# A change to a kernel

A Trainium2 kernel in raw Bass. Each change is traced through the code before it is run; then its result is given, and at the end why.

## The inputs

From the reference program:

~~~python
D_MODEL = 1024
BATCH = 1
SEQ = 256
DEPTH = 1
GRID_W = 64
CTX_LEN = 256
N_MIXERS = 2
N_CONV_LAYERS = (DEPTH + N_MIXERS - 1) // N_MIXERS
N_DELTA_LAYERS = DEPTH // N_MIXERS
CONV_WIDTH = 31
DN_HEADS = 8
DN_HEAD_DIM = D_MODEL // DN_HEADS
DN_SHORT_CONV = 5
DN_CHUNK = 64
N_DIRS = 2
DN_QKV = 3 * D_MODEL
DN_IN = 4 * D_MODEL + 2 * N_DIRS * DN_HEADS
FFN_HIDDEN = 4 * D_MODEL
EPS = 1e-6
DEPTH_2 = 2
BLOCK_Q = 128
MLA_HEADS = 6
MLA_Q_LORA = 384
MLA_KV_LORA = 256
MLA_NOPE = 64
MLA_ROPE = 32
MLA_V = 64
ROPE_THETA = 10000.0
DSA_HEADS = 5
DSA_DIM = 64
IDX_HEADS = 8
IDX_DIM = 64
DSA_TOPK = 256
SB_HEADS = 5
SB_DIM = 64
REL_BUCKETS = 32
REL_MAX_DIST = 128
D_FF = -(-8 * D_MODEL // (3 * 256)) * 256
PLE_DIM = 256
MIX_WIDTH = MLA_HEADS * MLA_V + DSA_HEADS * DSA_DIM + SB_HEADS * SB_DIM
D_IN = sum(IN_SPLITS)
_drawn_inputs = setup_inputs
def setup_inputs(seed=0):
    out = dict(first_inputs(seed))
    for name, value in second_inputs(seed + 1).items():
        if name != "x":
            out[name + "_2"] = value
    return out
def setup_inputs(seed=0):
    import zlib
    import numpy as np
    out = dict(_drawn_inputs(seed))
    spreads = {}
    factors = {'norm1_g': 5.307,
     'norm2_g': 3.363,
     'conv_b_pw1': 5.529,
     'conv_b_dw': 3.539,
     'conv_ln_g': 4.745,
     'conv_ln_b': 5.328,
     'conv_b_pw2': 4.036,
     'mla_q_norm_2': 7.229,
     'mla_kv_norm_2': 3.897,
     'ple_norm_2': 4.545}
    for name, (base, spread) in spreads.items():
        noise = np.random.default_rng([zlib.crc32(name.encode()), seed]).standard_normal(out[name].shape)
        drawn = base * np.exp(spread * noise) if base else spread * noise
        out[name] = __import__('jax').numpy.asarray(drawn.astype(out[name].dtype))
    for name, factor in factors.items():
        out[name] = (out[name] * factor).astype(out[name].dtype)
    return out
~~~

## The kernel

This version passes the check below. Parts that the changes do not touch are left out, as marked.

~~~python
from contextlib import ExitStack
import numpy as np
import concourse.bass as bass
from concourse import mybir
F32 = mybir.dt.float32
F32R = mybir.dt.float32r
BF16 = mybir.dt.bfloat16
ALU = mybir.AluOpType
ACT = mybir.ActivationFunctionType
AX = mybir.AxisListType
P = 128
D = 1024
KT = D // P
SEQ = 256
NB = SEQ // P
EPS = 1e-6
LAYERS = 2
SEG = 64
SEGS = SEQ // SEG
TAPS = 31
HALO = TAPS // 2
PADDED = SEG + 2 * HALO
FFN1 = 4 * D
MLP_CHUNK = 512
MLP_CHUNKS = FFN1 // MLP_CHUNK
HM, NOPE, ROPE, VD = 6, 64, 32, 64
HALF = ROPE // 2
QK = NOPE + ROPE
QL, KVL = 384, 256
HD = 5
HI = 8
HS = 5
DH = 64
TOPK = 64
BUCKETS, MAX_DIST = 32, 128
DFF = 2816
FF_CHUNK = 256
FF_CHUNKS = DFF // FF_CHUNK
PLE = 256
SLOT = 2048
RAW_SLOTS = 4
SPLIT_SLOTS = 3
LOOKAHEAD = SPLIT_SLOTS - 1
NEG = -1.0e30
TAKEN = -3.0e38
IDX_COLS = HI * DH + DH + HI
MLA_COLS = QL + KVL + ROPE
DSA_COLS = (HD + 2) * DH
SV = HS * DH
SB_COLS = 2 * (HS - 1) * DH
SV_COLS = SV + 2 * DH
UQ_COLS = HM * QK
UKV_COLS = HM * (NOPE + VD)
# ... lines 54 to 56 left out
def plan_units():
    units = []
    def add(stage, n, kts, cols, split=True):
        k0 = 0
        for i, k in enumerate(kts):
            units.append(dict(stage=stage, n=n, part=i, k0=k0, kts=k, cols=cols, split=split))
            k0 += k
# ... lines 64 to 93 left out
    at, split, landed = 0, 0, [0] * RAW_SLOTS
# ... lines 95 to 105 left out
UNITS, STREAM = plan_units()
SPLIT = [u for u in UNITS if u["split"]]
def units_of(stage, n=0):
    return [u for u in UNITS if u["stage"] == stage and u["n"] == n]
def last_of(stage, n=0):
    return units_of(stage, n)[-1]
C_ID, C_TRI, C_OPEN, C_CAUSAL, C_STRICT = (i * P for i in range(5))
C_COS = C_STRICT + P
C_SIN = C_COS + NB * HALF
C_HOT = C_SIN + NB * HALF
HOT = 3 * P
C_END = C_HOT + HOT
POOL_TILES = (0, 1, 2)
DVE_GROUPS = ((3, 4), (5, 6))
PE_TILE = 7
ROWS = ("b_mod1", "b_mod0", "b_mod2", "b_mod3", "b_mod4", "b_mod5", "norm1_g", "b_pw2")
PRODUCTS = 2
GATES = 4
DIAGONALS = 16
LOW_ROW = 32
V_C, V_BPW1, V_BDW, V_LNG, V_LNB, V_DW = 0, 8, 24, 32, 40, 48
V_END = V_DW + KT * TAPS
def build(nc, stream, x, p_t, vectors, rows, rel, consts, out):
    ctx = ExitStack()
    with ctx:
        def sb(name, shape, dt=F32):
            return ctx.enter_context(nc.sbuf_tensor(name, shape, dt))
        def sem(name):
            return ctx.enter_context(nc.semaphore(name))
        raw = sb("raw", [P, RAW_SLOTS, SLOT])
# ... lines 136 to 139 left out
        gh = sb("gh", [P, 5, SEQ], F32R)
# ... lines 141 to 165 left out
        ident = table[:, C_ID:C_ID + P]
# ... lines 167 to 170 left out
        ps = ctx.enter_context(nc.psum_tensor("ps", [P, 8, 512], F32))
        def carve(table, start=0):
            views, at = {}, start
            for name, size in table:
                views[name] = scratch[:, at:at + size]
                at += size
            assert at <= 16512, at
            return views
        one = carve([("upad", KT * SEGS * PADDED), ("sig", GATES * SEQ), ("cv", KT * SEQ), ("rs", SEQ), ("sq", KT * SEQ), ("csb", KT * P), ("shift", D),
                     ("g1", D), ("g2", D), ("vec", V_END), ("ones", P), ("rbb", HD * P)])
        upad = one["upad"].rearrange("p (f s t) -> p f s t", f=KT, s=SEGS)
        sig = one["sig"].rearrange("p (b t) -> p b t", b=GATES)
        cv = one["cv"].rearrange("p (f t) -> p f t", f=KT)
        sq = one["sq"].rearrange("p (f t) -> p f t", f=KT)
        csb = one["csb"].rearrange("p (k m) -> p k m", k=KT)
        vec = one["vec"]
        rows_raw = one["cv"][0:LOW_ROW + len(ROWS), KT * SEQ - D:]
        brows = gh[0:LOW_ROW + len(ROWS)].rearrange("p k m -> p (k m)")[:, 0:D]
        pick = gl[0:LOW_ROW + len(ROWS)].rearrange("p k m -> p (k m)")[:, 0:len(ROWS) * P].rearrange("p (i m) -> p i m", i=len(ROWS))
        dw = vec[:, V_DW:V_END].rearrange("p (f k) -> p f k", f=KT)
        hid1 = one["sq"][:, 0:NB * MLP_CHUNK].rearrange("p (b c) -> p b c", b=NB)
        taps = one["sq"][:, 0:PRODUCTS * len(POOL_TILES) * SEQ].rearrange("p (i f t) -> p i f t", i=PRODUCTS, f=len(POOL_TILES))
        diagonals = xs[:].rearrange("p b (i m) -> p (b i) m", m=P)
        rbb = one["rbb"][0:BUCKETS + 1, :].rearrange("p (h m) -> p h m", h=HD)
        rb = one["cv"][0:BUCKETS + 1, 0:HD]
        hot = one["cv"][0:BUCKETS + 1, 512:512 + HOT]
# ... lines 197 to 225 left out
        three = carve([("pp", NB * D), ("sg", NB * D), ("hid", NB * FF_CHUNK), ("silu", NB * FF_CHUNK), ("pT", 2 * SEQ)])
        pp = three["pp"].rearrange("p (b c) -> p b c", b=NB)
        sg = three["sg"].rearrange("p (b c) -> p b c", b=NB)
        hid2 = three["hid"].rearrange("p (b c) -> p b c", b=NB)
        silu2 = three["silu"].rearrange("p (b c) -> p b c", b=NB)
        pT = three["pT"].rearrange("p (t q) -> p t q", t=2)
        skew = nc.dram_tensor("skew", (HD, P * 3 * P), F32, kind="Internal").ap()
        landed = [sem(f"landed{i}") for i in range(RAW_SLOTS)]
        names = """used hi_done lo_done in_consts in_vec in_x in_rows in_rel in_gain in_lora in_p in_skew out_skew
        masks_done init_p silu_c csb_done relb_ps toep_done relb_done mod_evac gain_row gain_ps mod_mid scaled
        pick_done sumsq var_done rstd_done h_ready xs_mid xs_ready xT_ps xh_ready xl_ready sig_done glu_done
        tap_ready tap_added diag_ready diag_used conv_first tile_done tile_biased conv_step mean_ps cent_done
        sq_done var_ps deviation ln_scale ln_done silu_done yh_done yl_done pw2_ps res_step w1_ps relu_done
        hid_done hidT_ps gh_done gl_done mlp_ps iqT_done ikd_done iw_done ikT_ps ikT_done isc_ps relu_i isc_step
        topk_step sel_done lora_sq lora_var lora_rstd cn_done kr_done cnT_ps dsa_evac q7_done kv_done sb_evac
        sv_evac rope_t rope_done kf_done qkT_ps qT_done kT_done m_sc m_max m_nm m_exp m_inv m_pT_ps m_pT m_o
        mix_m s_z s_abs c4_evac s_e s_ln s_sp s_zs s_w s_o mix_s d_sc d_b d_s d_nm d_exp d_inv d_pT_ps d_pT d_o
        mix_d wo_ps gu_ps silu_g hid_g dn_ps ph_done pl_done proj_ps proj_evac0 proj_evac1 gate_ps sig_g gmul
        outs""".split()
        S = {n: sem(n) for n in names}
        block = ctx.enter_context(nc.Block())
        def product(eng, stage, n=0):
            eng.wait_ge(S["used"], last_of(stage, n)["index"] + 1)
        def block_product(eng, first, value, b, stage, n=0):
            if b == 0:
                eng.wait_ge(S[first], value)
            else:
                product(eng, stage, n)
        EMBED_AT = 4
        SB_GROUPS = ((slice(0, 3), slice(5, 8)), (slice(3, 5), slice(0, 2)))
        MOD_BANK = [0, 2, 0, 2, 4, 2]
        NORMS = 3 + 3 * LAYERS + 1
        LAST = NORMS - 1
        def nval(n, b):
            return 2 * n + b + 1
        def deferred(n):
            return 3 < n < LAST and n % 3 != 0
        def hval(n, b):
            return 2 * (n - 1) + b + 1
        def xsval(n, b):
            return 2 * (n if n < 2 else n - 1) + b + 1
        def tval(t, b):
            return 2 * t + b + 1
        def norm_of(t):
            return t if t < 2 else 3 + 3 * ((t - 2) // 4) + (0, None, 1, 2)[(t - 2) % 4]
        def before_T(t):
            if t == 0:
                return None
            if t == 1:
                return last_of("pw2")
            layer, k = (t - 2) // 4, (t - 2) % 4
            if k == 0:
                return last_of("w1", MLP_CHUNKS - 1) if layer == 0 else last_of(("gate", layer - 1))
            return (None, last_of(("sv", layer)), last_of(("wo", layer)), last_of(("gu", layer), FF_CHUNKS - 1))[k]
        GAIN_ROWS = ["norm1_g", "norm2_g", "final_g"] + [f"{k}{l}" for l in range(LAYERS) for k in ("attn", "ffn", "ple")] + ["final"]
        @block.sync
        def _(sp):
            def weights(units):
                for u in units:
                    if u["index"] >= RAW_SLOTS:
                        old = UNITS[u["index"] - RAW_SLOTS]
                        if old["split"]:
                            sp.wait_ge(S["lo_done"], old["s"] + 1)
                        else:
                            sp.wait_ge(S["used"], old["index"] + 1)
                    n = u["kts"] * u["cols"]
                    src = stream[u["offset"]:u["offset"] + P * n].rearrange("(p n) -> p n", p=P)
                    sp.dma_start(raw[:, u["slot"], 0:n], src).then_inc(landed[u["slot"]], 16)
            def row(dst, name, s):
                sp.dma_start(dst, rows[name].partition_broadcast(P)).then_inc(S[s], 16)
            def gain_row(n):
                if n >= 2:
                    sp.wait_ge(S["xs_ready"] if n - 2 != 2 else S["h_ready"],
                               xsval(n - 2, 1) if n - 2 != 2 else hval(3, 1))
                row(gain[:, n % 2, :], GAIN_ROWS[n], "in_gain")
            def lora_row(layer):
                if layer:
                    sp.wait_ge(S["cn_done"], 4 * layer)
                row(lora_gain[:], f"lora{layer}", "in_lora")
            sp.dma_start(vec, vectors).then_inc(S["in_vec"], 16)
            weights(UNITS[0:1])
            sp.dma_start(rows_raw, rows["stack"]).then_inc(S["in_rows"], 16)
# ... lines 308 to 313 left out
            weights(UNITS[2:first + 4])
            sp.wait_ge(S["toep_done"], 1)
            sp.dma_start(skew.rearrange("h (p d) -> p h d", p=P), toep).then_inc(S["out_skew"], 16)
            weights(UNITS[first + 4:first + 6])
            sp.wait_ge(S["out_skew"], 16)
            for slot, head in enumerate(ORDER5):
                src = skew[head, P - 1:P - 1 + P * (3 * P - 1)].rearrange("(p d) -> p d", p=P)[:, 0:2 * P]
                sp.dma_start(bias[:, slot, :], src).then_inc(S["in_skew"], 16)
            first += 6
            at = units_of(("mod", 2), 0)[0]["index"]
# ... lines 324 to 351 left out
        def _(act):
            fed = [0]
            def feed(unit, ahead=LOOKAHEAD):
                while fed[0] < min(unit["s"] + 1 + ahead, len(SPLIT)):
                    u = SPLIT[fed[0]]
                    act.wait_ge(landed[u["slot"]], u["landed"])
                    if u["s"] >= SPLIT_SLOTS:
                        act.wait_ge(S["used"], SPLIT[u["s"] - SPLIT_SLOTS]["index"] + 1)
                    n = u["kts"] * u["cols"]
                    nc.scalar.activation(hi[:, u["s"] % SPLIT_SLOTS, 0:n], raw[:, u["slot"], 0:n],
                                         ACT.Copy).then_inc(S["hi_done"], 1)
                    fed[0] += 1
            def squares(n):
                for b in range(NB):
                    if n:
                        act.wait_ge(S["h_ready"], hval(n, b))
                    else:
                        act.wait_ge(S["in_x"], 16)
                        act.wait_ge(S["init_p"], 2)
                    k = 2 * (n % 2) + b
                    dump = sg if deferred(n) else xs
                    nc.scalar.activation(dump[:, b, :], h[:, b, :], ACT.Square,
                                         accum_out=ss[:, k:k + 1]).then_inc(S["sumsq"], 1)
            def high_T(t):
                if before_T(t):
                    act.wait_ge(S["used"], before_T(t)["index"] + 1)
                for b in range(NB):
                    bank = 4 + 2 * b
                    act.wait_ge(S["xT_ps"], tval(t, b))
                    nc.scalar.activation(xh[:, :, b * P:(b + 1) * P],
                                         ps[:, bank:bank + 2, :].rearrange("p a (k m) -> p (a k) m", k=4),
                                         ACT.Copy).then_inc(S["xh_ready"], 1)
            act.wait_ge(S["in_vec"], 16)
            nc.scalar.activation(vec[:, V_C:V_C + KT], vec[:, V_C:V_C + KT], ACT.Silu).then_inc(S["silu_c"], 1)
            squares(0)
            act.wait_ge(S["gain_ps"], 1)
            nc.scalar.activation(gain[:, 0, :], ps[:, 4:6, :].rearrange("p a c -> p (a c)"), ACT.Copy).then_inc(S["gain_row"], 1)
            feed(units_of("pw1", 0)[0], 1)
            high_T(0)
            feed(units_of("pw1", 0)[0])
            act.wait_ge(S["relb_ps"], 1)
            nc.scalar.activation(toep.rearrange("p h d -> p (h d)"),
                                 ps[:, 0:4, :].rearrange("p a c -> p (a c)")[:, 0:HD * HOT], ACT.Copy).then_inc(S["toep_done"], 1)
            def tap_products(k):
                made = k - 1
                if k and made >= PRODUCTS:
                    act.wait_ge(S["tap_added"], made - PRODUCTS + 1)
                for i, f in enumerate(POOL_TILES):
                    src = upad[:, f, :, k:k + SEG]
                    dst = taps[:, made % PRODUCTS, i, :] if k else cv[:, f, :]
                    bias_ = vec[:, V_BDW + f:V_BDW + f + 1] if k == 0 else 0.0
                    ins = nc.scalar.activation(dst.rearrange("p (s t) -> p s t", s=SEGS), src, ACT.Identity,
                                               scale=dw[:, f, k:k + 1], bias=bias_)
                    ins.then_inc(S["tap_ready"] if k else S["conv_first"], 1)
            def diagonal(k):
                if k == 0:
                    act.wait_ge(S["xT_ps"], 2)
                if k >= DIAGONALS:
                    act.wait_ge(S["diag_used"], k - DIAGONALS + 1)
                nc.scalar.activation(diagonals[:, k % DIAGONALS, :], ident, ACT.Copy,
                                     scale=dw[:, PE_TILE, k:k + 1]).then_inc(S["diag_ready"], 1)
            def mod_copy(dst, v):
                product(act, ("mod", v), 3)
                nc.scalar.activation(dst, ps[:, MOD_BANK[v]:MOD_BANK[v] + 2, :].rearrange("p a c -> p (a c)"),
                                     ACT.Copy).then_inc(S["mod_evac"], 1)
            done = 0
            for f in range(KT):
# ... lines 419 to 422 left out
                nc.scalar.activation(sig[:, f % GATES, :], ps[:, 4 + f % 4, SEQ:2 * SEQ], ACT.Sigmoid,
                                     bias=vec[:, V_BPW1 + KT + f:V_BPW1 + KT + f + 1]).then_inc(S["sig_done"], 1)
                if f >= POOL_TILES[-1]:
                    if f == POOL_TILES[-1]:
# ... lines 427 to 442 left out
            nc.scalar.activation(cv[:, PE_TILE, :], ps[:, 5, 0:SEQ], ACT.Identity,
                                 bias=vec[:, V_BDW + PE_TILE:V_BDW + PE_TILE + 1]).then_inc(S["tile_biased"], 1)
            for i in range(2):
                act.wait_ge(S["cent_done"], i + 1)
# ... lines 447 to 449 left out
            act.wait_ge(S["var_ps"], 1)
            nc.scalar.activation(one["rs"], ps[:, 7, 0:SEQ], ACT.Sqrt, bias=epsilon[:]).then_inc(S["deviation"], 1)
            feed(units_of("pw2")[0], 1)
            act.wait_ge(S["used"], last_of("pw1", KT - 1)["index"] + 1)
            for i in range(KT // 2):
                act.wait_ge(S["ln_done"], i + 1)
                for f in (2 * i, 2 * i + 1):
                    nc.scalar.activation(sq[:, f, :], cv[:, f, :], ACT.Silu, scale=vec[:, V_LNG + f:V_LNG + f + 1],
                                         bias=vec[:, V_LNB + f:V_LNB + f + 1]).then_inc(S["silu_done"], 1)
                act.wait_ge(S["silu_done"], 2 * (i + 1))
                pair = slice(2 * i, 2 * i + 2)
                nc.scalar.activation(xh[:, pair, :], sq[:, pair, :], ACT.Copy).then_inc(S["yh_done"], 1)
                if i == 0:
                    mod_copy(one["g2"], 5)
# ... lines 464 to 467 left out
            for j in range(MLP_CHUNKS):
# ... lines 469 to 476 left out
                if j:
                    feed(last_of("w2", j - 1))
                    act.wait_ge(S["used"], last_of("w2", j - 1)["index"] + 1)
                for b in range(NB):
                    act.wait_ge(S["hidT_ps"], 2 * j + b + 1)
                    nc.scalar.activation(gh[:, 0:4, b * P:(b + 1) * P], ps[:, 6 + b, :].rearrange("p (k m) -> p k m", k=4),
                                         ACT.Copy).then_inc(S["gh_done"], 1)
            feed(last_of("w2", MLP_CHUNKS - 1))
            squares(2)
            ghv = 2 * MLP_CHUNKS
            for layer in range(LAYERS):
# ... lines 488 to 586 left out
                for j in range(FF_CHUNKS):
# ... lines 588 to 604 left out
                    else:
                        act.wait_ge(S["used"], last_of(("ukv", layer))["index"] + 1)
                    for b in range(NB):
                        act.wait_ge(S["hidT_ps"], 2 * (MLP_CHUNKS + FF_CHUNKS * layer + j) + b + 1)
                        nc.scalar.activation(gh[:, 0:2, b * P:(b + 1) * P],
                                             ps[:, 6 + b, 0:2 * P].rearrange("p (k m) -> p k m", k=2),
                                             ACT.Copy).then_inc(S["gh_done"], 1)
                feed(last_of(("dn", layer), FF_CHUNKS - 1))
                squares(n + 2)
                feed(last_of(("proj", layer)))
                act.wait_ge(S["proj_ps"], layer + 1)
                nc.scalar.activation(pp[:, 0, :], ps[:, 4:6, :].rearrange("p a c -> p (a c)"), ACT.Copy).then_inc(S["proj_evac0"], 1)
                high_T(t + 3)
                feed(last_of(("gate", layer)))
# ... lines 619 to 626 left out
        def _(pool):
            nc.gpsimd.memset(pow_half[:], -0.5).then_inc(S["init_p"], 1)
            nc.gpsimd.memset(neg_ones[:], -1.0).then_inc(S["init_p"], 1)
            nc.gpsimd.memset(one["ones"], 1.0 / D).then_inc(S["init_p"], 1)
            nc.gpsimd.memset(epsilon[:], EPS).then_inc(S["init_p"], 1)
            nc.gpsimd.memset(upad, 0.0).then_inc(S["init_p"], 1)
            pool.wait_ge(S["init_p"], 5)
            def rstds(n):
                for b in range(NB):
                    k = 2 * (n % 2) + b
                    pool.wait_ge(S["sumsq"], nval(n, b))
                    nc.gpsimd.tensor_scalar(var[:, k:k + 1], ss[:, k:k + 1], 1.0 / D, EPS, ALU.mult,
                                            ALU.add).then_inc(S["var_done"], 1)
                    pool.wait_ge(S["var_done"], nval(n, b))
                    nc.gpsimd.tensor_tensor(rstd[:, k:k + 1], var[:, k:k + 1], pow_half[:, 0:1],
                                            ALU.pow).then_inc(S["rstd_done"], 1)
# ... lines 643 to 665 left out
        def _(dve):
            fed = [0]
            def feed(unit, ahead=LOOKAHEAD):
                while fed[0] < min(unit["s"] + 1 + ahead, len(SPLIT)):
                    u = SPLIT[fed[0]]
                    n = u["kts"] * u["cols"]
                    slot = u["s"] % SPLIT_SLOTS
                    dve.wait_ge(S["hi_done"], u["s"] + 1)
                    nc.vector.tensor_tensor(lo[:, slot, 0:n], raw[:, u["slot"], 0:n], hi[:, slot, 0:n].bitcast(F32),
                                            ALU.subtract).then_inc(S["lo_done"], 1)
                    fed[0] += 1
# ... lines 677 to 688 left out
                    i.then_inc(S["h_ready"] if n == 2 else S["xs_ready"], 1)
            def low_T(t):
                for b in range(NB):
                    bank = 4 + 2 * b
                    dve.wait_ge(S["xh_ready"], tval(t, b))
                    sl = slice(b * P, (b + 1) * P)
                    nc.vector.tensor_tensor(xl[:, :, sl], ps[:, bank:bank + 2, :].rearrange("p a (k m) -> p (a k) m", k=4),
                                            xh[:, :, sl].bitcast(F32), ALU.subtract).then_inc(S["xl_ready"], 1)
            def mod_gain(v, n):
                product(dve, ("mod", v), 3)
                src = ps[:, MOD_BANK[v]:MOD_BANK[v] + 2, :].rearrange("p a c -> p (a c)")
                nc.vector.scalar_tensor_tensor(out=gain[:, n, :], in0=src, scalar=1.0, in1=gain[:, n, :], op0=ALU.add,
                                               op1=ALU.mult).then_inc(S["mod_mid"], 1)
                dve.wait_ge(S["mod_mid"], n + 1)
            dve.wait_ge(S["silu_c"], 1)
            nc.vector.tensor_copy(csb, vec[:, V_C:V_C + KT].rearrange("p (k a) -> p k a", a=1).broadcast_to([P, KT, P]))\
                .then_inc(S["csb_done"], 1)
            n = len(ROWS)
            dve.wait_ge(S["in_rows"], 16)
            nc.vector.tensor_copy(brows, rows_raw).then_inc(S["pick_done"], 1)
            dve.wait_ge(S["pick_done"], 1)
            low_rows = slice(LOW_ROW, LOW_ROW + n)
            nc.vector.tensor_tensor(brows[low_rows], rows_raw[low_rows], brows[low_rows].bitcast(F32),
                                    ALU.subtract).then_inc(S["pick_done"], 1)
            dve.wait_ge(S["in_consts"], 16)
            first_ones, second_ones = (ident[0:LOW_ROW + n, c:c + n].rearrange("p (i a) -> p i a", a=1)
                                       .broadcast_to([LOW_ROW + n, n, P]) for c in (0, LOW_ROW))
            nc.vector.tensor_tensor(pick, first_ones, second_ones, ALU.add).then_inc(S["pick_done"], 1)
            for dst, c in ((ident16[:], C_ID), (masks16[:, 0, :], C_CAUSAL), (masks16[:, 1, :], C_STRICT)):
                nc.vector.tensor_copy(dst, table[:, c:c + P]).then_inc(S["masks_done"], 1)
            dve.wait_ge(S["in_rel"], 32)
            nc.vector.tensor_copy(rbb, rb.rearrange("p (h a) -> p h a", a=1).broadcast_to([BUCKETS + 1, HD, P]))\
                .then_inc(S["relb_done"], 1)
            dve.wait_ge(S["gain_row"], 1)
            mod_gain(0, 0)
            for b in range(NB):
                dve.wait_ge(S["rstd_done"], nval(0, b))
                nc.vector.scalar_tensor_tensor(out=xs[:, b, :], in0=h[:, b, :], scalar=rstd[:, b:b + 1],
                                               in1=gain[:, 0, :], op0=ALU.mult, op1=ALU.mult).then_inc(S["scaled"], 1)
            feed(units_of("pw1", 0)[0], 1)
            product(dve, ("mod", 1), 3)
            for b in range(NB):
                dve.wait_ge(S["scaled"], b + 1)
                src = ps[:, MOD_BANK[1]:MOD_BANK[1] + 2, :].rearrange("p a c -> p (a c)")
                nc.vector.tensor_tensor(xs[:, b, :], xs[:, b, :], src, ALU.add).then_inc(S["xs_ready"], 1)
            low_T(0)
            def gate_values(f):
                feed(units_of("pw1", f)[0], min(LOOKAHEAD, KT - 1 - f))
                dve.wait_ge(S["sig_done"], f + 1)
                nc.vector.scalar_tensor_tensor(out=upad[:, f, :, HALO:HALO + SEG],
                                               in0=ps[:, 4 + f % 4, 0:SEQ].rearrange("p (s t) -> p s t", s=SEGS),
                                               scalar=vec[:, V_BPW1 + f:V_BPW1 + f + 1],
                                               in1=sig[:, f % GATES, :].rearrange("p (s t) -> p s t", s=SEGS),
                                               op0=ALU.add, op1=ALU.mult).then_inc(S["glu_done"], 1)
# ... lines 743 to 772 left out
            dve.wait_ge(S["deviation"], 1)
            nc.vector.reciprocal(one["rs"], one["rs"]).then_inc(S["ln_scale"], 1)
            dve.wait_ge(S["ln_scale"], 1)
            def low_silu(i):
                pair = slice(2 * i, 2 * i + 2)
                dve.wait_ge(S["yh_done"], i + 1)
                nc.vector.tensor_tensor(xl[:, pair, :], sq[:, pair, :], xh[:, pair, :].bitcast(F32),
                                        ALU.subtract).then_inc(S["yl_done"], 1)
# ... lines 781 to 790 left out
            rstep = [0]
            def residual(done, value, stage, index, scale_row, n=None):
                for b in range(NB):
                    block_product(dve, done, value, b, stage, index)
# ... lines 795 to 800 left out
                    else:
# ... lines 802 to 804 left out
                        nc.vector.tensor_tensor(h[:, b, :], xs[:, b, :], h[:, b, :], ALU.add).then_inc(S["h_ready"], 1)
            dve.wait_ge(S["mod_evac"], 1)
            residual("pw2_ps", 1, "pw2", 0, one["g1"])
            dve.wait_ge(S["mod_evac"], 2)
            normalise(1)
            feed(units_of("w1", 0)[0], 0)
# ... lines 811 to 820 left out
            feed(last_of("w2", MLP_CHUNKS - 1))
            dve.wait_ge(S["mod_evac"], 3)
            residual("mlp_ps", 1, "w2", MLP_CHUNKS - 1, one["g2"])
            normalise(2)
# ... lines 825 to 866 left out
                def top_keys(r0, r1):
                    for r in range(r0, r1):
                        for b in (1, 0):
                            if r:
                                dve.wait_ge(S["topk_step"], tstep[0] - 1)
                            nc.vector.max(top8[:, b, :], work[b]).then_inc(S["topk_step"], 1)
                            tstep[0] += 1
                        for b in (1, 0):
                            dve.wait_ge(S["topk_step"], tstep[0] - 1)
                            nc.vector.match_replace(work[b], top8[:, b, :], work[b], TAKEN).then_inc(S["topk_step"], 1)
                            tstep[0] += 1
# ... lines 878 to 928 left out
                def mix_out(name, o, banks, at, heads, inv, between=None):
                    for i, b in enumerate((1, 0)):
                        if i and between:
                            between()
                        dve.wait_ge(S[o], 2 * layer + i + 1)
                        dst = xs[:, b, at:at + heads * DH].rearrange("p (h d) -> p h d", h=heads)
                        src = ps[:, banks[b], 0:heads * DH].rearrange("p (h d) -> p h d", h=heads)
                        if inv is None:
                            nc.vector.tensor_copy(dst, src).then_inc(S[name], 1)
                        else:
                            r = row_inv[:, heads * b:heads * (b + 1)].rearrange("p (h a) -> p h a", a=1)
                            nc.vector.tensor_tensor(dst, src, r.broadcast_to([P, heads, DH]), ALU.mult).then_inc(S[name], 1)
                mix_out("mix_m", "m_o", [3, 2], 0, HM, True, between=lambda: top_keys(7, TOPK // 8))
                def softplus(g):
                    heads, banks = SB_GROUPS[g]
                    dve.wait_ge(S["s_ln"], len(SB_GROUPS) * layer + g + 1)
                    nc.vector.scalar_tensor_tensor(out=sbt[:, heads, :], in0=ps[:, banks, 0:3 * P], scalar=0.0,
                                                   in1=sbt[:, heads, :], op0=ALU.max, op1=ALU.add).then_inc(S["s_sp"], 1)
# ... lines 947 to 1016 left out
        def _(pe):
            def used(ins, u):
                ins.then_inc(S["used"], 1)
            def parts(u):
                n = u["kts"] * u["cols"]
                s = u["s"] % SPLIT_SLOTS
                pe.wait_ge(S["lo_done"], u["s"] + 1)
                return (hi[:, s, 0:n].rearrange("p (k c) -> p k c", k=u["kts"]),
                        lo[:, s, 0:n].rearrange("p (k c) -> p k c", k=u["kts"]))
            def three(out, ah, al, wh, wl, start, stop, skip=False, activation_first=True):
                ins = None
                passes = ((ah, wh), (al, wh), (ah, wl))
                for i, (a, w) in enumerate(passes):
                    l, r = (a, w) if activation_first else (w, a)
                    ins = nc.tensor.matmul(out, l, r, start=start and i == 0, stop=stop and i == 2,
                                           skip_group_check=skip)
                return ins
            def token_major(units, ah, al, columns, place, done=None, opened=False, waits=None):
                k_total = sum(u["kts"] for u in units)
                for u in units:
# ... lines 1037 to 1049 left out
            def transposes_T(t, before=None):
                norm = norm_of(t) if t >= 2 and (t - 2) % 4 != 1 or t < 2 else None
                for b in range(NB):
                    bank = 4 + 2 * b
                    if norm is not None:
                        pe.wait_ge(S["xs_ready"], xsval(norm, b))
                    if before:
                        before(b)
                    for k in range(KT):
                        ins = nc.tensor.transpose(ps[:, bank + k // 4, (k % 4) * P:(k % 4 + 1) * P],
                                                  xs[:, b, k * P:(k + 1) * P], ident)
                    ins.then_inc(S["xT_ps"], 1)
            def xT(t):
                def waits(u, b):
                    if u["part"] == 0:
                        pe.wait_ge(S["xl_ready"], tval(t, b))
                return waits
            def mod_vector(v, q0=0, q1=4):
                bank = MOD_BANK[v]
                for q in range(q0, q1):
                    u = units_of(("mod", v), q)[0]
                    pe.wait_ge(landed[u["slot"]], u["landed"])
                    w = raw[:, u["slot"], :].rearrange("p (k c) -> p k c", k=KT)
                    dst = ps[:, bank + q // 2, (q % 2) * 256:(q % 2 + 1) * 256]
                    for k in range(KT):
                        nc.tensor.matmul(dst, csb[:, k, :], w[:, k, :], start=(k == 0), stop=False)
                    if v == 0 and q == 0:
                        pe.wait_ge(S["pick_done"], 3)
                    ins = nc.tensor.matmul(dst, pick[:, v, :], brows[:, q * 256:(q + 1) * 256], start=False, stop=True)
                    used(ins, u)
            pe.wait_ge(S["csb_done"], 1)
            mod_vector(0, 0, 1)
            for i in range(2):
                ins = nc.tensor.matmul(ps[:, 4 + i, :], pick[:, ROWS.index("norm1_g"), :], brows[:, i * 512:(i + 1) * 512],
                                       start=True, stop=True)
            ins.then_inc(S["gain_ps"], 1)
            mod_vector(0, 1, 4)
            mod_vector(1)
            transposes_T(0)
            pe.wait_ge(S["relb_done"], 1)
            for head in range(HD):
                at = 0
                while at < HOT:
                    bank, c = (head * HOT + at) // 512, (head * HOT + at) % 512
                    n = min(HOT - at, 512 - c)
                    ins = nc.tensor.matmul(ps[:, bank, c:c + n], rbb[:, head, :], hot[:, at:at + n], start=True, stop=True)
                    at += n
            ins.then_inc(S["relb_ps"], 1)
            for f in range(KT):
                u = units_of("pw1", f)[0]
# ... lines 1100 to 1111 left out
                used(ins, u)
            pe.wait_ge(S["toep_done"], 1)
            mod_vector(2)
            def tile_taps(k0, k1):
                for k in range(k0, k1):
                    pe.wait_ge(S["diag_ready"], k + 1)
                    ins = nc.tensor.matmul(ps[:, 5, 0:SEQ], diagonals[:, k % DIAGONALS, :], upad[:, PE_TILE, :, k:k + SEG],
                                           start=(k == 0), stop=(k == TAPS - 1))
                    ins.then_inc(S["diag_used"] if k < TAPS - 1 else S["tile_done"], 1)
# ... lines 1121 to 1126 left out
            mod_vector(4, 2, 4)
            pe.wait_ge(S["mod_evac"], 2)
            mod_vector(5, 0, 2)
            pe.wait_ge(S["init_p"], 5)
            order = DVE_GROUPS[0] + POOL_TILES + (PE_TILE,) + DVE_GROUPS[1]
            for i, f in enumerate(order):
# ... lines 1133 to 1138 left out
                ins = nc.tensor.matmul(ps[:, 6, 0:SEQ], one["ones"], cv[:, f, :], start=(i == 0), stop=(i == KT - 1))
# ... lines 1140 to 1143 left out
                ins = nc.tensor.matmul(ps[:, 7, 0:SEQ], one["ones"], sq[:, f, :], start=(f == 0), stop=(f == KT - 1))
# ... lines 1145 to 1147 left out
            def open_pw2(b):
                for i, c in enumerate(halves):
                    nc.tensor.matmul(ps[:, 2 * b + i, :], pick[:, ROWS.index("b_pw2"), :], brows[:, c], start=True, stop=False)
            def pw2_waits(u, b):
                pe.wait_ge(S["yl_done"], u["part"] + 1)
                if u["part"] == 0 and b == 1:
                    pe.wait_ge(S["mod_evac"], 3)
                    open_pw2(1)
            open_pw2(0)
# ... lines 1157 to 1176 left out
                def waits(u, b, j=j):
                    if j == 0:
                        xw(u, b)
                    if j and u["part"] == 0:
                        pe.wait_ge(S["relu_done"], 2 * (j - 1) + b + 1)
# ... lines 1182 to 1254 left out
                def lora_product(stage, cols, k0):
                    u = units_of((stage, layer))[0]
                    wh, wl = parts(u)
                    for b in range(NB):
                        sl = slice(b * P, (b + 1) * P)
                        for k in range(u["kts"]):
                            for i in range(2):
                                c = slice(i * cols // 2, (i + 1) * cols // 2)
                                ins = three(ps[:, 2 * b + i, 0:cols // 2], gh[:, k0 + k, sl], gl[:, k0 + k, sl],
                                            wh[:, k, c], wl[:, k, c], start=k == 0, stop=k == u["kts"] - 1)
                    used(ins, u)
# ... lines 1266 to 1348 left out
                def group_heads(g):
                    heads, banks = SB_GROUPS[g]
                    return [(hh, banks.start + hh - heads.start) for hh in range(heads.start, heads.stop)]
                def logits(g):
                    for hh, bank in group_heads(g):
                        r, tq, tk = rows_of[hh]
                        nc.tensor.matmul(ps[:, bank, 0:2 * P], sT[r, tk, 0:P], sT[r, tq, :], start=True, stop=False,
                                         skip_group_check=True)
                        nc.tensor.matmul(ps[:, bank, 2 * P:3 * P], sT[r, tk, P:2 * P], sT[r, tq, P:2 * P], start=False,
                                         stop=False, skip_group_check=True)
                        for c in (0, 2):
                            ins = nc.tensor.matmul(ps[:, bank, c * P:(c + 1) * P], ident16[:], masks16[:, 1, :], start=False,
                                                   stop=True, skip_group_check=True)
                    ins.then_inc(S["s_z"], 1)
                def logit_sums(g):
                    pe.wait_ge(S["s_sp"], len(SB_GROUPS) * layer + g + 1)
                    for hh, bank in group_heads(g):
                        for dst, w, src in ((slice(0, P), tri, slice(0, P)), (slice(P, 2 * P), tri, slice(P, 2 * P)),
                                            (slice(P, 2 * P), neg_ones[:], slice(2 * P, 3 * P)),
                                            (slice(2 * P, 3 * P), tri, slice(2 * P, 3 * P))):
                            ins = nc.tensor.matmul(ps[:, bank, dst], w, sbt[:, hh, src], start=False, stop=True,
                                                   skip_group_check=True)
                    ins.then_inc(S["s_zs"], 1)
# ... lines 1372 to 1393 left out
                def dsa_logits(b):
                    nk = P * (b + 1)
                    for slot, head in enumerate(ORDER5):
                        r = slice(DH * (head % 2), DH * (head % 2) + DH)
                        ins = nc.tensor.matmul(ps[:, (2 if b else 5) + slot // 2, (slot % 2) * SEQ:(slot % 2) * SEQ + nk],
                                               dT[r, head // 2, b * P:(b + 1) * P], dkT[r, 0:nk], start=True, stop=True)
                    ins.then_inc(S["d_sc"], 1)
# ... lines 1401 to 1457 left out
                    def waits(u, b, j=j, k_=k_):
                        if j == 0:
                            xw(u, b)
                        elif u["part"] == 0:
                            pe.wait_ge(S["hid_g"], 2 * (k_ - 1) + b + 1)
# ... lines 1463 to 1514 left out
    for tab, at in ((np.cos(ang), C_COS), (np.sin(ang), C_SIN)):
# ... lines 1516 to 1518 left out
def lay_out(inputs):
    g = lambda n: np.ascontiguousarray(inputs[n])
    flat = np.empty(STREAM, np.float32)
    def put(stage, n, w):
        for u in units_of(stage, n):
            part = w[u["k0"] * P:(u["k0"] + u["kts"]) * P]
            assert part.shape[1] == u["cols"]
            flat[u["offset"]:u["offset"] + part.size] = part.reshape(u["kts"], P, u["cols"]).transpose(1, 0, 2).reshape(-1)
    wm = g("w_mod")[0]
    order = [1, 0, 2, 3, 4, 5]
    for v, src in enumerate(order):
        for q in range(4):
            put(("mod", v), q, wm[:, src * D + q * 256:src * D + (q + 1) * 256])
    pw1 = g("conv_w_pw1")[0]
    for f in range(KT):
        put("pw1", f, np.concatenate([pw1[:, f * P:(f + 1) * P], pw1[:, D + f * P:D + (f + 1) * P]], 1))
    put("pw2", 0, g("conv_w_pw2")[0])
    w1, w2 = g("mlp_w1")[0], g("mlp_w2")[0]
    for j in range(MLP_CHUNKS):
        put("w1", j, w1[:, j * MLP_CHUNK:(j + 1) * MLP_CHUNK])
        put("w2", j, w2[j * MLP_CHUNK:(j + 1) * MLP_CHUNK])
    for layer in range(LAYERS):
        w = g("w_in_2")[layer]
        at = np.cumsum([0, QL, KVL, ROPE, HD * DH, DH, DH, HI * DH, DH, HI, HS * DH, HS * DH, HS * DH])
# ... lines 1543 to 1565 left out
    stack.update(b_pw2=g("conv_b_pw2")[0], norm1_g=g("norm1_g")[0])
# ... lines 1567 to 1582 left out
def kernel(**inputs):
    import concourse.bacc as bacc
    from concourse.bass_utils import run_bass_kernel_spmd as run
    nc = bacc.Bacc("TRN2", target_bir_lowering=False, num_devices=1)
    arrays = lay_out(inputs)
    aps = {n: nc.dram_tensor(n, a.shape, mybir.dt.from_np(a.dtype), kind="ExternalInput").ap() for n, a in arrays.items()}
    rows = {n[4:]: ap for n, ap in aps.items() if n.startswith("row_")}
    out = nc.dram_tensor("out", (SEQ, D), F32, kind="ExternalOutput").ap()
    build(nc, aps["stream"], aps["x"], aps["p_t"], aps["vectors"], rows, aps["rel"], aps["consts"], out)
    r = run(nc, [arrays], core_ids=[0])
    return r.results[0]["out"].reshape(1, SEQ, D)
~~~

## The check

Each version is built for the chip and then run in the instruction-level simulator with its race detector on. The run must end, and the outputs must be finite and agree with the reference within bounds. A version can fail by a data race, a semaphore race, a deadlock, NaN or inf, wrong values, a read of memory that it has not written, or a refusal by the build. The simulator fills memory that was never written with NaN and refuses most reads of bytes that still belong to an earlier tile.

## Change 1, to the kernel above

~~~diff
--- before.py
+++ after.py
@@ -14,6 +14,7 @@
 SEQ = 256
 NB = SEQ // P
 EPS = 1e-6
+QUARTER_AT = (0, 512, 256, 768)
 LAYERS = 2
 SEG = 64
 SEGS = SEQ // SEG
@@ -177,13 +178,14 @@
             assert at <= 16512, at
             return views
         one = carve([("upad", KT * SEGS * PADDED), ("sig", GATES * SEQ), ("cv", KT * SEQ), ("rs", SEQ), ("sq", KT * SEQ), ("csb", KT * P), ("shift", D),
-                     ("g1", D), ("g2", D), ("vec", V_END), ("ones", P), ("rbb", HD * P)])
+                     ("g1", D), ("g2", D), ("vec", V_END), ("ones", P), ("rbb", HD * P), ("stage", 2 * 256), ("sel", P), ("sel1", 1)])
         upad = one["upad"].rearrange("p (f s t) -> p f s t", f=KT, s=SEGS)
         sig = one["sig"].rearrange("p (b t) -> p b t", b=GATES)
         cv = one["cv"].rearrange("p (f t) -> p f t", f=KT)
         sq = one["sq"].rearrange("p (f t) -> p f t", f=KT)
         csb = one["csb"].rearrange("p (k m) -> p k m", k=KT)
         vec = one["vec"]
+        stage = one["stage"].rearrange("p (i c) -> p i c", i=2)
         rows_raw = one["cv"][0:LOW_ROW + len(ROWS), KT * SEQ - D:]
         brows = gh[0:LOW_ROW + len(ROWS)].rearrange("p k m -> p (k m)")[:, 0:D]
         pick = gl[0:LOW_ROW + len(ROWS)].rearrange("p k m -> p (k m)")[:, 0:len(ROWS) * P].rearrange("p (i m) -> p i m", i=len(ROWS))
@@ -232,7 +234,7 @@
         skew = nc.dram_tensor("skew", (HD, P * 3 * P), F32, kind="Internal").ap()
         landed = [sem(f"landed{i}") for i in range(RAW_SLOTS)]
         names = """used hi_done lo_done in_consts in_vec in_x in_rows in_rel in_gain in_lora in_p in_skew out_skew
-        masks_done init_p silu_c csb_done relb_ps toep_done relb_done mod_evac gain_row gain_ps mod_mid scaled
+        masks_done quarter_sb mod_sum sel_step init_p silu_c csb_done relb_ps toep_done relb_done mod_evac gain_row gain_ps mod_mid scaled
         pick_done sumsq var_done rstd_done h_ready xs_mid xs_ready xT_ps xh_ready xl_ready sig_done glu_done
         tap_ready tap_added diag_ready diag_used conv_first tile_done tile_biased conv_step mean_ps cent_done
         sq_done var_ps deviation ln_scale ln_done silu_done yh_done yl_done pw2_ps res_step w1_ps relu_done
@@ -254,6 +256,8 @@
         EMBED_AT = 4
         SB_GROUPS = ((slice(0, 3), slice(5, 8)), (slice(3, 5), slice(0, 2)))
         MOD_BANK = [0, 2, 0, 2, 4, 2]
+        def quarter_place(v, q):
+            return ps[:, MOD_BANK[v] + q % 2, (q // 2) * 256:(q // 2 + 1) * 256]
         NORMS = 3 + 3 * LAYERS + 1
         LAST = NORMS - 1
         def nval(n, b):
@@ -383,9 +387,17 @@
                                          ACT.Copy).then_inc(S["xh_ready"], 1)
             act.wait_ge(S["in_vec"], 16)
             nc.scalar.activation(vec[:, V_C:V_C + KT], vec[:, V_C:V_C + KT], ACT.Silu).then_inc(S["silu_c"], 1)
+            def quarter(i):
+                act.wait_ge(S["used"], units_of(("mod", i // 4), i % 4)[0]["index"] + 1)
+                if i >= 2:
+                    act.wait_ge(S["mod_sum"], i - 1)
+                nc.scalar.activation(stage[:, i % 2, :], quarter_place(i // 4, i % 4), ACT.Copy).then_inc(S["quarter_sb"], 1)
+            quarter(0)
             squares(0)
             act.wait_ge(S["gain_ps"], 1)
             nc.scalar.activation(gain[:, 0, :], ps[:, 4:6, :].rearrange("p a c -> p (a c)"), ACT.Copy).then_inc(S["gain_row"], 1)
+            for i in range(1, 8):
+                quarter(i)
             feed(units_of("pw1", 0)[0], 1)
             high_T(0)
             feed(units_of("pw1", 0)[0])
@@ -695,7 +707,10 @@
                     nc.vector.tensor_tensor(xl[:, :, sl], ps[:, bank:bank + 2, :].rearrange("p a (k m) -> p (a k) m", k=4),
                                             xh[:, :, sl].bitcast(F32), ALU.subtract).then_inc(S["xl_ready"], 1)
             def mod_gain(v, n):
-                product(dve, ("mod", v), 3)
+                if v == 0:
+                    dve.wait_ge(S["mod_sum"], 4)
+                else:
+                    product(dve, ("mod", v), 3)
                 src = ps[:, MOD_BANK[v]:MOD_BANK[v] + 2, :].rearrange("p a c -> p (a c)")
                 nc.vector.scalar_tensor_tensor(out=gain[:, n, :], in0=src, scalar=1.0, in1=gain[:, n, :], op0=ALU.add,
                                                op1=ALU.mult).then_inc(S["mod_mid"], 1)
@@ -714,6 +729,10 @@
             first_ones, second_ones = (ident[0:LOW_ROW + n, c:c + n].rearrange("p (i a) -> p i a", a=1)
                                        .broadcast_to([LOW_ROW + n, n, P]) for c in (0, LOW_ROW))
             nc.vector.tensor_tensor(pick, first_ones, second_ones, ALU.add).then_inc(S["pick_done"], 1)
+            nc.vector.tensor_reduce(one["sel1"], ident.rearrange("p (j c) -> p c j", c=32)[:, 0, :], AX.X, ALU.add)\
+                .then_inc(S["sel_step"], 1)
+            dve.wait_ge(S["sel_step"], 1)
+            nc.vector.tensor_copy(one["sel"], one["sel1"].broadcast_to([P, P])).then_inc(S["sel_step"], 1)
             for dst, c in ((ident16[:], C_ID), (masks16[:, 0, :], C_CAUSAL), (masks16[:, 1, :], C_STRICT)):
                 nc.vector.tensor_copy(dst, table[:, c:c + P]).then_inc(S["masks_done"], 1)
             dve.wait_ge(S["in_rel"], 32)
@@ -726,7 +745,7 @@
                 nc.vector.scalar_tensor_tensor(out=xs[:, b, :], in0=h[:, b, :], scalar=rstd[:, b:b + 1],
                                                in1=gain[:, 0, :], op0=ALU.mult, op1=ALU.mult).then_inc(S["scaled"], 1)
             feed(units_of("pw1", 0)[0], 1)
-            product(dve, ("mod", 1), 3)
+            dve.wait_ge(S["mod_sum"], 8)
             for b in range(NB):
                 dve.wait_ge(S["scaled"], b + 1)
                 src = ps[:, MOD_BANK[1]:MOD_BANK[1] + 2, :].rearrange("p a c -> p (a c)")
@@ -1077,14 +1096,37 @@
                         pe.wait_ge(S["pick_done"], 3)
                     ins = nc.tensor.matmul(dst, pick[:, v, :], brows[:, q * 256:(q + 1) * 256], start=False, stop=True)
                     used(ins, u)
+            def column_quarters(i):
+                u = units_of(("mod", i // 4), i % 4)[0]
+                pe.wait_ge(landed[u["slot"]], u["landed"])
+                w = raw[:, u["slot"], :].rearrange("p (k c) -> p k c", k=KT)
+                dst = quarter_place(i // 4, i % 4)
+                for step in range(2):
+                    for j in range(4):
+                        k = 2 * j + step
+                        ins = nc.tensor.matmul(dst[32 * j:32 * j + 32], csb[:, k, 0:32], w[:, k, :], start=step == 0, stop=step == 1)
+                used(ins, u)
+                return ins
+            def quarter_sum(i):
+                v, q = i // 4, i % 4
+                dst = quarter_place(v, q)
+                pe.wait_ge(S["quarter_sb"], i + 1)
+                if i == 0:
+                    pe.wait_ge(S["sel_step"], 2)
+                nc.tensor.matmul(dst, one["sel"], stage[:, i % 2, :], start=True, stop=False)
+                nc.tensor.matmul(dst, pick[:, v, :], brows[:, QUARTER_AT[q]:QUARTER_AT[q] + 256], start=False,
+                                 stop=True).then_inc(S["mod_sum"], 1)
             pe.wait_ge(S["csb_done"], 1)
-            mod_vector(0, 0, 1)
+            column_quarters(0)
+            pe.wait_ge(S["pick_done"], 3)
             for i in range(2):
                 ins = nc.tensor.matmul(ps[:, 4 + i, :], pick[:, ROWS.index("norm1_g"), :], brows[:, i * 512:(i + 1) * 512],
                                        start=True, stop=True)
             ins.then_inc(S["gain_ps"], 1)
-            mod_vector(0, 1, 4)
-            mod_vector(1)
+            for i in range(1, 8):
+                column_quarters(i)
+                quarter_sum(i - 1)
+            quarter_sum(7)
             transposes_T(0)
             pe.wait_ge(S["relb_done"], 1)
             for head in range(HD):
@@ -1528,7 +1570,8 @@
     order = [1, 0, 2, 3, 4, 5]
     for v, src in enumerate(order):
         for q in range(4):
-            put(("mod", v), q, wm[:, src * D + q * 256:src * D + (q + 1) * 256])
+            at = src * D + (QUARTER_AT[q] if v < 2 else q * 256)
+            put(("mod", v), q, wm[:, at:at + 256])
     pw1 = g("conv_w_pw1")[0]
     for f in range(KT):
         put("pw1", f, np.concatenate([pw1[:, f * P:(f + 1) * P], pw1[:, D + f * P:D + (f + 1) * P]], 1))
~~~

### Trace

1. The hunks, in order.
- `QUARTER_AT = (0, 512, 256, 768)` is a new constant.
- `carve` for `one` gains `stage` (512), `sel` (128) and `sel1` (1), with a `stage` view [P, 2, 256].
- Semaphores `quarter_sb`, `mod_sum`, `sel_step` are new.
- `quarter_place(v, q)` maps a quarter to bank `MOD_BANK[v] + q % 2`, half `q // 2`.
- ACT: `quarter(i)` copies PSUM to `stage[:, i % 2]`; `quarter(0)` stands before `squares(0)`, 1 to 7 after the gain copy.
- DVE: `mod_gain(0, 0)` waits for `mod_sum` 4, the shift add for `mod_sum` 8; two new instructions build `sel`.
- PE: `column_quarters` and `quarter_sum` replace `mod_vector(0)` and `mod_vector(1)`; the `pick_done` wait moves.
- `lay_out` permutes column quarters for v < 2.

2. Space. In floats, `one` held 3008 + 1024 + 2048 + 256 + 2048 + 1024 + 1024 + 1024 + 1024 + 296 + 128 + 640 = 13544. Adding 641 gives 14185, below the asserted 16512. The new pieces are appended, so no older view moves. The build-level name `stage` is shadowed by the `stage` parameters of `product`, `block_product` and `lora_product`, which are their own locals.

3. Do the column positions agree? For v = 0, q = 0 sits in bank 0 columns 0-255, q = 1 in bank 1 columns 0-255, q = 2 in bank 0 columns 256-511, q = 3 in bank 1 columns 256-511. Flattened over `ps[:, 0:2, :]` these start at 0, 512, 256, 768, which is `QUARTER_AT`. `put` loads weights from `src * D + QUARTER_AT[q]`, and `quarter_sum` takes `brows` from the same place. For v = 1 the banks are 2 and 3 with the same layout. For v ≥ 2 `mod_vector` keeps `q * 256`, as does `put`.

4. Is the arithmetic complete? For j = 0..3, `k = 2 * j + step` covers 0,2,4,6 and then 1,3,5,7, so partitions 32j..32j+31 hold the sum of k = 2j and 2j + 1. `csb` is a broadcast over m, so the 32 rows are equal. `sel1` sums identity columns 0, 32, 64, 96 and is 1 on partitions 0, 32, 64, 96. Contracting `sel` with `stage` adds those four rows and leaves the total on all 128 partitions. The zero rows multiply finite data, since the four strips cover every row of `stage`. `pick` and `brows` add the bias once. The reduce and copies are into F32 views.

5. Do four open groups in one bank spoil each other? The first four matmuls each have `start=True` in one bank, but at partitions 0, 32, 64, 96. The Trainium skill (PSUM page) limits the clear to the bank × the quadrants written, and states that groups in different quadrants of one bank are independent. M = 32 fills one quadrant exactly, so step 1 accumulates on its own partial. All four use the full row range, so the hazard between row tiles does not arise.

6. Is a 32-column output legal, at 96 in particular? The operand is [128, 32], the output [32, 256], within one bank. The Trainium skill (TensorE page) lists output starts 0/32/64/96 and measures 16-tile packing, so partition 96 is a lawful column tile. That page also notes an `xbus_sel` quadrant 3 as unsupported, yet the four-column packing was measured. No `skip_group_check` is given here; how the group check keys regions is not printed, so that is residual doubt.

7. Does a later start erase an open group? PE order is col0, gain, col1, sum0, col2, sum1, and so on to col7, sum6, sum7. Col2 clears bank 0, but sum0 has both its matmuls ahead of it, and matmuls complete in program order. Col3 follows sum1 in bank 1 likewise. Clearing drops bits, not data, so the finished quarter remains. Col4 opens bank 2. sum(i) itself begins with `start=True` over 128 partitions and overwrites the partials.

8. Do ACT and PE meet in a bank? `quarter(i)` waits for `used` at unit i plus 1. While it reads bank i % 2 of its pair, PE can run sum(i-1) and col(i+1). For i = 2: quarter(2) reads bank 0; sum1 and col3 write bank 1. For i = 3: bank 1 against sum2 in bank 0 and col4 in bank 2. sum(i) waits for `quarter_sb` i + 1. For i = 7: bank 3 against sum6 in bank 2. No collision is left.

9. The `stage` slots. quarter(2) overwrites slot 0 after `mod_sum` ≥ 1, raised by sum0's last matmul; quarter(7) waits for 6, which is sum5, the prior reader of slot 1. Each semaphore has one incrementing engine in order, so no wait is met by the wrong increment.

10. DVE readers. `mod_gain(0, 0)` after `mod_sum` 4 reads banks 0 and 1; PE is then in banks 2 and 3. The shift add after 8 reads 2 and 3; PE goes to `transposes_T(0)` in banks 4-7, held by `xs_ready`. Banks 4 and 5 were read by the gain copy, which precedes `gain_row`, `mod_gain`, `scaled` and `xs_ready`. The relative-bias matmuls into banks 0-3 come after those transposes, so after both DVE adds.

11. The `sel` chain: `sel_step` 1 is waited for before the broadcast copy, and PE waits for 2 before sum0. `pick_done` 3 is now waited for after col0, which uses neither `pick` nor `brows`, and before the gain matmuls, which do. `ident` follows `in_consts`.

12. A cycle? sum1 needs quarter(1), which follows `squares(0)` (needs `in_x`, `init_p` 2) and `gain_ps`; gain matmuls precede col1. Thus col3 now depends on `in_x`. The SP lines that issue x are left out; nothing printed holds it behind a later `used`. `sel` needs only `in_consts`, already required by `pick`. `gain_row` is raised before quarter(1), so DVE is not blocked either. `used` rises in the same unit order, so raw slots free as before, col i after its landing.

13. Weighing. The riskiest access is the four interleaved groups per bank, closed by `dst[32 * j:32 * j + 32]` giving each its own quadrant; the ACT read is closed by `pe.wait_ge(S["quarter_sb"], i + 1)`. No printed line yields a race, wrong sum or cycle. The forecast is a pass, with a builder refusal of the column tiles as the main remaining risk.

Verdict before the run: it passes the check (chance of passing: 77 in 100).

### Result

The version passed the check. It also gave the right result on a Trainium2 chip.

## Why change 1 passed

A near version failed with a data race:

~~~text
RaceCondition: Single-core race (core 0)
WRITE(gh) without proper synchronization with prior op READ(gh) which is PE instruction #9, but this WRITE is only synchronized with PE instructions through #0.
Prior Instruction I-3459 :  PE Matmult out=[dt.float32@ps_set+2048:[[4096, 128], [1, 512]]] in=[dt.float32r@gh_set:[[1280, 40], [1, 512]], dt.float32r@gl_set+768:[[1280, 40], [1, 128]]] start_tensor_calc=True stop_tensor_calc=True tile_size=(64, 128) tile_position=(0, 0) 
Current Instruction I-2044 : DVE TensorCopy wait:S[in_rows]>=16 out=[dt.float32r@gh_set:[[1280, 40], [1, 1024]]] in=[dt.float32@scratch_set+5056:[[16512, 40], [1, 1024]]]  update:S[pick_done]++1
~~~

From that version to this one:

~~~diff
--- before.py
+++ after.py
@@ -1114,5 +1114,4 @@
                 if i == 0:
                     pe.wait_ge(S["sel_step"], 2)
-                    pe.wait_ge(S["pick_done"], 3)
                 nc.tensor.matmul(dst, one["sel"], stage[:, i % 2, :], start=True, stop=False)
                 nc.tensor.matmul(dst, pick[:, v, :], brows[:, QUARTER_AT[q]:QUARTER_AT[q] + 256], start=False,
@@ -1120,4 +1119,5 @@
             pe.wait_ge(S["csb_done"], 1)
             column_quarters(0)
+            pe.wait_ge(S["pick_done"], 3)
             for i in range(2):
                 ins = nc.tensor.matmul(ps[:, 4 + i, :], pick[:, ROWS.index("norm1_g"), :], brows[:, i * 512:(i + 1) * 512],
~~~

`brows` lives in `gh` and `pick` in `gl`; DVE fills both and raises `pick_done` three times. The old `mod_vector(0, 0, 1)` held `pe.wait_ge(S["pick_done"], 3)` ahead of its bias matmul, and so ahead of the gain matmuls behind it on the same queue. The change removes that call, and `column_quarters(0)` touches neither `pick` nor `brows`, so the first reader is now the pair of `norm1_g` gain matmuls. The added `pe.wait_ge(S["pick_done"], 3)` directly before them keeps the order.

The near version has that wait only inside `quarter_sum`, at `i == 0`, after the gain matmuls. The message names exactly this pair. PE I-3459 writes `ps_set+2048`, which is bank 4, and reads `gl_set+768`, which is `pick` row 6, `norm1_g`, together with `gh`. DVE I-2044 is `tensor_copy(brows, rows_raw)`. Nothing orders them.

The deciding rule comes from the message and the code: with no drain or barrier between, a read of what another engine or a DMA writes needs a wait ahead of it on the reading queue that covers the write, directly or through a chain of other engines' waits. The chip page states that engines synchronise only through semaphores.

The interleaved column groups hold because each output of 32 rows fills one quadrant, and the PSUM page keeps `first_mm` clears to the quadrants written.

The trace in hindsight. The forecast was right. Step 11 decided the case: `pick_done` 3 "is now waited for after col0, which uses neither `pick` nor `brows`, and before the gain matmuls, which do". Step 13 ranked the four interleaved groups as riskiest, while the near run failed at the wait step 11 had closed. Recounted: 13544 + 641 = 14185, and `cv` at 4032 puts `rows_raw` at 5056, the offset in the message.

The passed run in the simulator settles step 6's doubt about the group check; the correct chip result covers the column tile at partition 96 for this shape. Step 12's view of the x load rests partly on left-out SP lines; the finished run shows no deadlock. The trace named no fault in this version.

To carry over. When a call that contained a semaphore wait is replaced on a queue, find the first later instruction on that queue that reads the guarded buffers, and check that the wait still stands before it, not only before the matmul it used to sit next to.
